# A change to a kernel

A Trainium2 kernel in raw Bass. Each change is traced through the code before it is run; then its result is given, and at the end why.

## The inputs

From the reference program:

~~~python
D_MODEL = 2048
BATCH = 1
SEQ = 512
DEPTH = 1
MEM_LEN = 256
HEAD_DIM = 128
N_CONV_GROUPS = 4
CONV_W = N_CONV_GROUPS * HEAD_DIM
CONV_K = 31
N_FOX_HEADS = 8
FOX_W = N_FOX_HEADS * HEAD_DIM
N_MEM_HEADS = 4
MEM_W = N_MEM_HEADS * HEAD_DIM
MIX_W = CONV_W + FOX_W + MEM_W
Q_BLOCK = 128
EPS = 1e-6
FORGET_BIAS_INIT = 2.0
SPLITS = (
    CONV_W,
    2 * CONV_W,
    3 * CONV_W,
    3 * CONV_W + FOX_W,
    3 * CONV_W + 2 * FOX_W,
    3 * CONV_W + 3 * FOX_W,
    3 * CONV_W + 3 * FOX_W + N_FOX_HEADS,
    3 * CONV_W + 4 * FOX_W + N_FOX_HEADS,
    3 * CONV_W + 4 * FOX_W + N_FOX_HEADS + MEM_W,
)
D_IN = 3 * CONV_W + 4 * FOX_W + N_FOX_HEADS + 2 * MEM_W
CHUNK = 64
MIX_WIDTH = D_MODEL
ATT_WIDTH = MIX_WIDTH // 2
HG_WIDTH = MIX_WIDTH - ATT_WIDTH
ATT_HEAD_DIM = 128
ATT_HEADS = ATT_WIDTH // ATT_HEAD_DIM
ATT_LEFT_CHUNKS = 8
ATT_BAND = ATT_LEFT_CHUNKS + 1
MAX_REL = 128
HG_EXPAND = 128
HG_HEADS = HG_WIDTH // HG_EXPAND
HG_KDIM = HG_EXPAND
def setup_inputs(seed=0):
    out = dict(first_inputs(seed))
    for name, value in second_inputs(seed + 1).items():
        if name != "x":
            out[name + "_2"] = value
    return out
def setup_inputs(seed=0):
    import zlib
    import numpy as np
    out = dict(_drawn_inputs(seed))
    spreads = {}
    factors = {'norm_g': 2.717,
     'mem_norm_g': 8.0,
     'b_f': 52.144,
     'conv_b': 7.751,
     'conv_ln_g': 5.496,
     'conv_ln_b': 8.0,
     'b_ada_2': 5.746,
     'q_norm_g_2': 8.0,
     'k_norm_g_2': 8.0,
     'rel_bias_2': 2.972,
     'lower_bounds_2': 2.842}
    for name, (base, spread) in spreads.items():
        noise = np.random.default_rng([zlib.crc32(name.encode()), seed]).standard_normal(out[name].shape)
        drawn = base * np.exp(spread * noise) if base else spread * noise
        out[name] = __import__('jax').numpy.asarray(drawn.astype(out[name].dtype))
    for name, factor in factors.items():
        out[name] = (out[name] * factor).astype(out[name].dtype)
    return out
~~~

## The kernel

This version passes the check below. Parts that the changes do not touch are left out, as marked.

~~~python
from contextlib import ExitStack
import concourse.bass as bass
from concourse import mybir
ALU = mybir.AluOpType
ACT = mybir.ActivationFunctionType
AX_X = mybir.AxisListType.X
F32 = mybir.dt.float32
F32R = mybir.dt.float32r
BF16 = mybir.dt.bfloat16
U16 = mybir.dt.uint16
P = 128
D = 2048
KT = D // P
S = 512
QT = S // P
MEM = 256
MT = MEM // P
CHUNK = 64
HCHUNK = P
NCH = S // HCHUNK
HALVES = (64, 32, 16, 8, 4, 2, 1)
NLEV = len(HALVES) + 1
# ... lines 23 to 27 left out
NATT = 8
# ... lines 29 to 38 left out
NEG = -1e30
# ... lines 40 to 73 left out
class Count:
    def __init__(self, sem, **per):
        self.sem, self.base, self.per = sem, {}, {}
        n = 0
        for name, (iters, _) in PHASES.items():
            self.base[name], self.per[name] = n, per.get(name, 0)
            n += iters * per.get(name, 0)
    def at(self, phase, i, k):
        return self.per[phase] * i + (1 + self.base[phase] + k)
class Order:
    def __init__(self, eng, sem):
        self.eng, self.sem, self.n = eng, sem, 0
    def step(self, ins):
        self.n += 1
        ins.then_inc(self.sem, 1)
    def settle(self):
        if self.n:
            self.eng.wait_ge(self.sem, self.n)
# ... lines 92 to 97 left out
def build(nc, wt, ada, bias, xT, memT, pw, cols_d, consts_d, starts_d, masks_d, spill, c_row, cum_rows, out):
    ctx = ExitStack()
    with ctx:
        def sb(name, shape, dt=F32, stack=ctx):
            return stack.enter_context(nc.sbuf_tensor(name, shape, dt))
        def sem(name):
            return ctx.enter_context(nc.semaphore(name))
# ... lines 105 to 111 left out
        w_hi = sb("w_hi", [P, 2, D], F32R)
# ... lines 113 to 120 stand in the diff
        whole = sb("whole", [P, 4])
        gall = sb("gall", [P, KT])
        hcol = sb("hcol", [P, 8, NHG])
        cn = sb("cn", [P, QT, NFOX])
        r1c = sb("r1c", [P, QT])
        stat = sb("stat", [P, 6, QT])
        ssq_a = sb("ssq_a", [P, S])
# ... lines 128 to 135 stand in the diff
        one_c, eps_c = col("one"), col("eps")
# ... lines 137 to 152 left out
        second = ExitStack()
# ... lines 154 to 159 stand in the diff
        hq, hk, stage2 = hqk[:, 0, :], hqk[:, 1, :], hqk
        hb = sb("hb", [P, S], F32, third)
        heb = sb("heb", [P, S], F32, third)
        hqd = sb("hqd", [P, S], F32, third)
        hkd = sb("hkd", [P, S], F32, third)
        hz = sb("hz", [P, 2, S], F32, third)
        hd = sb("hd", [P, 2, S], F32, third)
        hvT = sb("hvT", [P, S], F32, third)
# ... lines 168 to 173 stand in the diff
        ps_p = ctx.enter_context(nc.psum_tensor("ps_p", [P, 2, S], F32))
        ps_s = ctx.enter_context(nc.psum_tensor("ps_s", [P, 2, S], F32))
        ps_t = ctx.enter_context(nc.psum_tensor("ps_t", [P, 2, S], F32))
        ps_o = ctx.enter_context(nc.psum_tensor("ps_o", [P, S], F32))
        ps_x = ctx.enter_context(nc.psum_tensor("ps_x", [P, S], F32))
# ... lines 179 to 212 left out
        scores_full = Count(sem("scores_full"), memh=2, fox=4, att=4, hg=NLEV)
        scores_free = Count(sem("scores_free"), memh=2, fox=4, att=4, hg=NLEV)
# ... lines 215 to 231 left out
        side_in = Count(sem("side_in"), xnorm=2, cums=1, gate=2, att=2, hg=1)
# ... lines 233 to 248 left out
        norm2_tiles = Count(sem("norm2_tiles"), norm2=16)
# ... lines 250 to 255 stand in the diff
        decay_exp = Count(sem("decay_exp"), hg=1)
        level_diff = Count(sem("level_diff"), hg=NLEV)
        level_exps = Count(sem("level_exps"), hg=NLEV)
        query_ready = Count(sem("query_ready"), hg=1)
        level_in = Count(sem("level_in"), hg=NLEV)
# ... lines 261 to 268 left out
        credited = [w_hi_done, w_split, proj_done, *evac, moving, moving_hi] + [
            c.sem for c in (
                qk_ready, scores_full, scores_free, max_ready, exp_done, probs_ready, probsT_full,
# ... lines 272 to 278 stand in the diff
        CAUSAL_T = [0, 512, 896, 1152]
# ... lines 280 to 289 left out
        def slot(phase, j):
            return (TILE0[phase] + j) % 2
        def loop(eng, phase, body, peel=0, head=0, order=None):
            n = PHASES[phase][0]
            def once(i):
                if order is not None:
                    order.again()
                body(i)
                if order is not None:
                    order.settle()
            if order is not None:
                order.settle()
            for i in range(head):
                once(i)
            if n - peel - head > 1:
                with eng.Fori(head, n - peel) as i:
                    once(i)
            else:
                peel = n - head
            for i in range(n - peel, n):
                once(i)
# ... lines 311 to 377 left out
                sp.wait_ge(bias_used.sem, bias_used.at("att", i, 0))
# ... lines 379 to 387 left out
            sp.wait_ge(query_decayed.sem, query_decayed.at("hg", 7, 1))
# ... lines 389 to 401 left out
        def _(pe):
            mm = pe.matmul
            def project(phase, i, j, hi=act_hi, lo=act_lo, n=S, order=range(KT), hooks=None, use=None):
                s = slot(phase, j)
                pe.wait_ge(w_split, tile_no(phase, i, j) + 2)
                pe.wait_ge(evac[s], half(phase, i, j) + 1)
                for at, k in enumerate(order):
                    if use == "y":
                        pe.wait_ge(moving, 1 + KT + at + 1)
                    elif use == "h":
                        pe.wait_ge(h_odd, at // 2 + 1) if at % 2 else pe.wait_ge(moving, 1 + 2 * KT + at // 2 + 1)
                    elif use == "y2":
                        pe.wait_ge(moving, 1 + 2 * KT + KT // 2 + at + 1)
                    wh, wl = w_hi[:, s, k * P:(k + 1) * P], w_lo[:, s, k * P:(k + 1) * P]
                    o = ps_p[:, s, 0:n]
                    mm(o, wh, hi[:, k, 0:n], start=at == 0, stop=False)
                    mm(o, wh, lo[:, k, 0:n], start=False, stop=False)
                    last = mm(o, wl, hi[:, k, 0:n], start=False, stop=at == KT - 1)
                    if at == KT - 1:
                        last.then_inc(proj_done, 1)
                    if hooks and at in hooks:
                        hooks[at]()
            def side(phase, i, k, body):
                pe.wait_ge(side_free.sem, side_free.at(phase, i, k))
                body().then_inc(side_full.sem, 1)
            def turn_value(phase, i, k, src, n):
                def body():
                    pe.wait_ge(value_ready.sem, value_ready.at(phase, i, 1))
                    for t in range(n):
                        last = pe.transpose(ps_x[:, t * P:(t + 1) * P], src[:, t * P:(t + 1) * P], ident)
                    return last
                side(phase, i, k, body)
# ... lines 434 to 440 left out
            def x_sum():
                pe.wait_ge(s_const, 32)
                pe.wait_ge(side_in.sem, side_in.at("xnorm", 0, 2))
                mm(ps_x[:, :], ones, ssq_a[:, :], start=True, stop=False)
                return mm(ps_x[:, :], ones, r1[:, :], start=False, stop=True)
            def quad():
                banks = (ps_s[:, 0, :], ps_s[:, 1, :], ps_t[:, 0, :], ps_t[:, 1, :])
                for k in range(KT):
# ... lines 449 to 456 left out
                    for m in range(4):
                        c = slice((n * 4 + m) * P, (n * 4 + m + 1) * P)
                        wh, wl = w_hi[:, g % 2, c], w_lo[:, g % 2, c]
                        mm(banks[m], wh, act_hi[:, k, :], start=k == 0, stop=False)
                        mm(banks[m], wh, act_lo[:, k, :], start=False, stop=False)
                        last = mm(banks[m], wl, act_hi[:, k, :], start=False, stop=k == KT - 1)
# ... lines 463 to 465 left out
                            last.then_inc(quad_done, 1)
# ... lines 467 to 488 stand in the diff
                pe.wait_ge(probsT_ready.sem, probsT_ready.at(phase, i, max(j - 1, 0)))
                for t in range(j, QT):
# ... lines 491 to 527 left out
            def c_columns():
                pe.wait_ge(side_in.sem, side_in.at("cums", 0, 1))
# ... lines 530 to 532 left out
                for t in range(QT, 2 * QT):
                    last = pe.transpose(ps_x[:, t * NFOX:(t + 1) * NFOX], r1[0:NFOX, (t - QT) * P:(t - QT + 1) * P],
                                        ident[0:NFOX, 0:NFOX])
                return last
            side("cums", 0, 0, c_columns)
            def fox(i):
# ... lines 539 to 548 stand in the diff
                                            11: lambda: turn_probs("fox", i, 2, tp[:, 0, :]),
                                            12: lambda: turn_probs("fox", i, 3, tp[:, 0, :])})
                weigh("fox", i, 1, qkv[:, 3, :], tp[:, 1, :])
            loop(pe, "fox", fox)
            def channel_sum(k):
                def body():
                    pe.wait_ge(side_in.sem, side_in.at("gate", 0, k + 1))
# ... lines 556 to 577 left out
            def both_sums():
                pe.wait_ge(squares_added.sem, squares_added.at("out1", 7, 1))
                mm(ps_o[:, :], ones, ssq_b[:, :], start=True, stop=False)
                mm(ps_x[:, :], ones, ssq_a[:, :], start=True, stop=False)
                pe.wait_ge(squares_ready.sem, squares_ready.at("out1", 7, 4))
                mm(ps_o[:, :], ones, wk[:, 3, :], start=False, stop=True)
                return mm(ps_x[:, :], ones, wk[:, 1, :], start=False, stop=True)
            side("norm2", 0, 0, both_sums)
# ... lines 586 to 597 stand in the diff
                                            14: lambda: turn_probs("att", i, 2, tp2[:, 0, :]),
                                            15: lambda: turn_probs("att", i, 3, tp2[:, 0, :])})
                weigh("att", i, 3, qkv2[:, 3, :], tp2[:, 1, :])
            loop(pe, "att", att)
            def hg(i):
                def level(n):
                    def body():
                        pe.wait_ge(scores_free.sem, scores_free.at("hg", i, max(n - 1, 0)))
                        if n:
                            pe.wait_ge(level_in.sem, level_in.at("hg", i, n + 1))
                            left = right = hz[:, (n - 1) % 2, :]
                        else:
                            pe.wait_ge(query_ready.sem, query_ready.at("hg", i, 1))
                            left, right = hk, hq
                        for t in range(QT):
                            c = slice(t * P, (t + 1) * P)
                            moving, o = (right[:, c], ps_s[:, 0, c]) if n == 0 else (
                                right_halves(right[:, c], HALVES[n - 1]),
                                blocks(ps_s[:, n % 2, t * P // 2:(t + 1) * P // 2], HALVES[n - 1]))
                            last = mm(o, left[:, c], moving, start=True, stop=True, skip_group_check=True)
                        last.then_inc(scores_full.sem, 1)
                    return body
                def turn_keys():
                    pe.wait_ge(level_in.sem, level_in.at("hg", i, 1))
# ... lines 622 to 624 left out
                def chunk_states():
                    pe.wait_ge(side_free.sem, side_free.at("hg", i, 2))
                    pe.wait_ge(states_ready.sem, states_ready.at("hg", i, 0))
# ... lines 628 to 632 left out
                def within():
                    pe.wait_ge(heads_done.sem, heads_done.at("hg", i, 0))
                    pe.wait_ge(scores_masked.sem, scores_masked.at("hg", i, 1))
                    for t in range(QT):
                        mm(ps_o[:, t * P:(t + 1) * P], hvn[:, t, :], hA[:, t, :], start=t == 0, stop=False,
                           skip_group_check=True)
                def across():
                    pe.wait_ge(query_decayed.sem, query_decayed.at("hg", i, 1))
                    pe.wait_ge(states_ready.sem, states_ready.at("hg", i, 1))
                    for n in range(1, NCH):
                        c = slice(n * HCHUNK, (n + 1) * HCHUNK)
# ... lines 644 to 657 stand in the diff
            o = Order(act, own["act"])
            fn = act.activation
            act.preload_act_table_set("natural_log_exp_and_others")
            def split(phase, i, j, ahead=1):
                t = tile_no(phase, i, j) + ahead
                if isinstance(t, int) and t >= NTILES:
                    return
                s = (TILE0[phase] + j + ahead) % 2
                act.wait_ge(s_raw[s], 16 * (half(phase, i, j + ahead) + 1))
                act.wait_ge(proj_done, t if not isinstance(t, int) else max(t, 1))
                fn(w_hi[:, s, :], raw[:, s, :], ACT.Copy).then_inc(w_hi_done, 1)
# ... lines 669 to 681 left out
            def sigmoid(phase, i, j, k, src, dst):
                if src is None:
                    act.wait_ge(proj_done, tile_no(phase, i, j) + 2)
                    src = ps_p[:, slot(phase, j), :]
                else:
                    act.wait_ge(gate_in.sem, gate_in.at(phase, i, k))
                softplus(dst, src).then_inc(gate_soft.sem, 1)
# ... lines 689 to 692 left out
            def x_hi(g):
                for k in range(4 * g, 4 * g + 4):
                    if g == 0:
                        act.wait_ge(s_first[k], 16)
                        c = slice(k * S, (k + 1) * S)
                        fn(w_hi[:, 0, c], raw[:, 0, c], ACT.Copy).then_inc(first_hi, 1)
# ... lines 699 to 772 left out
            def memh(i):
# ... lines 774 to 778 left out
                for t in range(QT):
                    e = fn(tp[:, 0, t * MEM:(t + 1) * MEM], ps_s[:, t // 2, t % 2 * MEM:(t % 2 + 1) * MEM], ACT.Exp,
                           bias=stat[:, 1, t:t + 1], accum_out=stat[:, 2, t:t + 1])
# ... lines 782 to 807 left out
            def value_out(phase, i, j, dst):
                act.wait_ge(proj_done, tile_no(phase, i, j) + 2)
                o.step(fn(dst, ps_p[:, slot(phase, j), :], ACT.Copy))
                o.settle()
                act.sem_inc(evac[slot(phase, j)], 1)
                act.sem_inc(value_ready.sem, 1)
# ... lines 814 to 821 left out
                    exps("fox", i, t, tp[:, 0, :])
# ... lines 823 to 860 left out
            def y_hi(order_):
                for k in order_:
                    fn(act_hi[:, k, :], Y[:, k, :], ACT.Copy).then_inc(moving_hi, 1)
            act.wait_ge(proj_done, tile_no("out1", 0, 0) + 1)
            act.wait_ge(heads_done.sem, heads_done.at("fox", 7, 1))
# ... lines 866 to 871 left out
            def squares(i, j):
# ... lines 873 to 875 left out
                fn(wk[:, s, :], y, ACT.Square).then_inc(squares_ready.sem, 1)
# ... lines 877 to 889 left out
            rows(r1[:, :], ps_x[:, :], D, wk[:, 2, :]).then_inc(norm2_rows.sem, 1)
            act.wait_ge(norm2_mean.sem, norm2_mean.at("norm2", 0, 1))
            rows(wk[:, 2, :], wk[:, 3, :], D, wk[:, 2, :]).then_inc(norm2_rows.sem, 1)
            for k in range(KT):
                act.wait_ge(norm2_tiles.sem, norm2_tiles.at("norm2", 0, k + 1))
                h = h_ring[k % 2][k // 2 % 2]
                if k % 2 == 0:
                    fn(act_hi[:, k, :], h, ACT.Identity, bias=mod[:, k:k + 1]).then_inc(moving_hi, 1)
                else:
                    o.step(fn(h, h, ACT.Identity, bias=mod[:, k:k + 1]))
                    o.settle()
                    fn(act_hi[:, k, :], h, ACT.Copy).then_inc(h_full, 1)
            def att(i):
                def norm(j):
# ... lines 904 to 910 stand in the diff
                    o.settle()
                    act.sem_inc(side_free.sem, 1)
                    fn(wk[:, 1, :], wk[:, 1, :], ACT.Exp, scale=-0.5).then_inc(rms_rows.sem, 1)
# ... lines 914 to 921 left out
                    exps("att", i, t, tp2[:, 0, :])
                value_out("att", i, 2, qkv2[:, 2, :])
                split("att", i, 3)
                exps("att", i, 3, tp2[:, 0, :])
# ... lines 926 to 930 left out
            def hg(i):
                split("hg", i, 0)
                act.wait_ge(proj_done, tile_no("hg", i, 0) + 2)
                softplus(wk[:, 1, :], ps_p[:, slot("hg", 0), :]).then_inc(gate_soft.sem, 1)
                split("hg", i, 1)
                act.wait_ge(gate_log.sem, gate_log.at("hg", i, 1))
                act.wait_ge(level_in.sem, level_in.at("hg", i, 0))
                act.wait_ge(scores_full.sem, scores_full.at("hg", i, 0))
# ... lines 939 to 941 left out
                fn(hd[:, 0, :], wk[:, 0, :], ACT.Ln, scale=hcol[:, 1, bass.ds(i, 1)],
                   bias=hcol[:, 2, bass.ds(i, 1)]).then_inc(forget_log.sem, 1)
                act.wait_ge(decay_ready.sem, decay_ready.at("hg", i, 1))
                fn(heb[:, :], hb[:, :], ACT.Exp).then_inc(decay_exp.sem, 1)
                def level_exp(n):
                    act.wait_ge(level_diff.sem, level_diff.at("hg", i, n + 1))
                    d = hd[:, n % 2, :]
                    if n:
                        o.step(fn(d, d, ACT.Abs))
# ... lines 951 to 955 left out
                split("hg", i, 2)
# ... lines 957 to 968 stand in the diff
                o.settle()
                act.sem_inc(side_free.sem, 1)
                fn(ssq_a[:, :], ssq_a[:, :], ACT.Exp, scale=-0.5).then_inc(rms_rows.sem, 1)
            loop(act, "hg", hg, order=o)
            act.wait_ge(proj_done, tile_no("out2", 0, 0) + 1)
            for k in range(KT):
                if k == KT - 1:
                    act.wait_ge(heads_done.sem, heads_done.at("hg", 7, 1))
                elif k == 0:
                    act.wait_ge(heads_done.sem, heads_done.at("hg", 7, 0))
                fn(act_hi[:, k, :], Y[:, k, :], ACT.Copy).then_inc(moving_hi, 1)
# ... lines 980 to 984 left out
        def _(dve):
            o = Order(dve, own["dve"])
            tt, ts, stt = dve.tensor_tensor, dve.tensor_scalar, dve.scalar_tensor_tensor
            def do(ins):
                o.step(ins)
                o.settle()
            def split(phase, i, j, ahead=1):
                t = tile_no(phase, i, j) + ahead
                if isinstance(t, int) and t >= NTILES:
                    return
                s = (TILE0[phase] + j + ahead) % 2
                dve.wait_ge(w_hi_done, t + 2)
                tt(w_lo[:, s, :], raw[:, s, :], w_hi[:, s, :].bitcast(F32), ALU.subtract).then_inc(w_split, 1)
            def log_sigmoid(phase, i, j, k, dst):
                dve.wait_ge(gate_soft.sem, gate_soft.at(phase, i, k))
                stt(dst, ps_p[:, slot(phase, j), :], 0.0, dst, ALU.min, ALU.subtract).then_inc(gate_log.sem, 1)
# ... lines 1001 to 1003 left out
            def x_lo(g):
                for k in range(4 * g, 4 * g + 4):
# ... lines 1006 to 1011 left out
                    stt(act_lo[:, k, :], Y[:, k, :], col("norm_g", k), act_hi[:, k, :].bitcast(F32), ALU.mult,
                        ALU.subtract).then_inc(moving, 1)
# ... lines 1014 to 1017 left out
            def x_sums(g):
                for k in range(4 * g + 1, 4 * g + 4, 2):
# ... lines 1020 to 1025 left out
                    ins.then_inc(sq_y if k < KT - 1 else side_in.sem, 1)
# ... lines 1027 to 1030 left out
            def log_sigmoid_z(phase, i, k, z, dst):
                dve.wait_ge(gate_soft.sem, gate_soft.at(phase, i, k))
                stt(dst, z, 0.0, dst, ALU.min, ALU.subtract).then_inc(gate_log.sem, 1)
                dve.wait_ge(gate_sig.sem, gate_sig.at(phase, i, k))
            def mem_lows(g):
                for k in range(4 * g, 4 * g + 4):
                    dve.wait_ge(mem_high, k + 1)
                    dve.wait_ge(mem_sq, k + 1)
                    stt(mem_lo[:, k, :], mem_raw[:, k, :], col("mem_norm_g", k), mem_hi[:, k, :].bitcast(F32), ALU.mult,
                        ALU.subtract).then_inc(mem_split, 1)
# ... lines 1041 to 1050 left out
            x_sums(3)
            split("quad", 0, 3)
            do(dve.memset(upad[:, :, 0:TAPS - 1], 0.0))
            dve.wait_ge(s_const, 32)
            l0, l1 = col("lower_bounds_2", 0, 8), col("lower_bounds_2", 8, 8)
            do(tt(hcol[:, 0, :], l0, l1, ALU.max))
            do(tt(hcol[:, 3, :], l0, hcol[:, 0, :], ALU.subtract))
            tt(hcol[:, 4, :], l1, hcol[:, 0, :], ALU.subtract).then_inc(conv_in, 1)
            banks = (ps_s[:, 0, :], ps_s[:, 1, :], ps_t[:, 0, :], ps_t[:, 1, :])
# ... lines 1060 to 1070 left out
            def conv(i):
# ... lines 1072 to 1083 left out
                tt(upad[:, 2 + i, TAPS - 1:TAPS - 1 + S], ps_p[:, s1, :], wk[:, 0, :], ALU.mult).then_inc(evac[s1], 1)
# ... lines 1085 to 1087 left out
            dve.wait_ge(evac[slot("conv", 1)], half("conv", 1, 1) + 2)
# ... lines 1089 to 1139 left out
            def silu_z(phase, i, j, e, k=1):
# ... lines 1141 to 1143 left out
                dve.sem_inc(evac[slot(phase, j)], 1)
                log_sigmoid_z(phase, i, k, z, e)
                do(tt(wk[:, 3, :], z, e, ALU.mult))
            def silu_gate(phase, i, j, e, k=1):
                log_sigmoid(phase, i, j, k, e)
                do(tt(wk[:, 3, :], ps_p[:, slot(phase, j), :], e, ALU.mult))
                dve.sem_inc(evac[slot(phase, j)], 1)
            def memh(i):
# ... lines 1152 to 1158 left out
                dve.sem_inc(evac[slot("memh", 0)], 1)
# ... lines 1160 to 1177 left out
                tt(Y[:, 12 + i, :], ps_o[:, :], wk[:, 3, :], ALU.mult).then_inc(heads_done.sem, 1)
            loop(dve, "memh", memh, order=o)
            o.settle()
            o.again()
            def soft_in(phase, i, t, add):
                dve.wait_ge(scores_full.sem, scores_full.at(phase, i, t + 1))
                pr = (tp if phase == "fox" else tp2)[:, 0, :]
# ... lines 1185 to 1190 stand in the diff
                dve.wait_ge(exp_done.sem, exp_done.at(phase, i, t + 1))
# ... lines 1192 to 1195 left out
                if t < QT - 1:
# ... lines 1197 to 1202 left out
            def ada_step(phase, i, j):
                per, g0 = ADA_PER[phase], ADA_G0[phase]
                for n in range(sum(ADA_AT[phase][:j]), sum(ADA_AT[phase][:j + 1])):
                    w = ada_ring[:, n % 2, :]
                    dve.wait_ge(s_ada[n % 2], 8 * per * i + 16 * ((g0 + n) // 2 + 1))
                    dve.tensor_tensor_reduce(
                        out=w, in0=w, in1=c_all[:, n % 2 * ADA_PIECE:(n % 2 + 1) * ADA_PIECE], scale=1.0, scalar=0.0,
                        op0=ALU.mult, op1=ALU.add, accum_out=halves[:, n:n + 1]).then_inc(ada_used, 1)
# ... lines 1211 to 1220 left out
            def fox(i):
# ... lines 1222 to 1224 left out
                dve.wait_ge(proj_done, tile_no("fox", i, 0) + 2)
                do(stt(qkv[:, 0, :], ps_p[:, slot("fox", 0), :], SCALE, r1[:, :], ALU.mult, ALU.mult))
                dve.sem_inc(evac[slot("fox", 0)], 1)
# ... lines 1228 to 1231 left out
                dve.wait_ge(proj_done, tile_no("fox", i, 1) + 2)
                do(tt(qkv[:, 1, :], ps_p[:, slot("fox", 1), :], r1[:, :], ALU.mult))
                dve.sem_inc(evac[slot("fox", 1)], 1)
# ... lines 1235 to 1247 left out
                dve.wait_ge(heads_full.sem, heads_full.at("fox", i, 1))
# ... lines 1249 to 1335 left out
            tt(wk[:, 3, :], wk[:, 3, :], r1[:, :], ALU.mult).then_inc(norm2_mean.sem, 1)
            dve.wait_ge(norm2_rows.sem, norm2_rows.at("norm2", 0, 2))
            do(tt(wk[:, 2, :], wk[:, 2, :], r1[:, :], ALU.mult))
            def h_lo(k):
                dve.wait_ge(moving_hi, 1 + 2 * KT + k // 2 + 1)
                stt(act_lo[:, k, :], h_ring[0][k // 2 % 2], mod[:, k:k + 1], act_hi[:, k, :].bitcast(F32), ALU.add,
                    ALU.subtract).then_inc(moving, 1)
            for k in range(KT):
# ... lines 1344 to 1347 left out
                if k % 2:
# ... lines 1349 to 1354 stand in the diff
                    s = slot("att", j)
                    do(stt(qkv2[:, j, :], ps_p[:, s, :], gcol, wk[:, 1, :], ALU.mult, ALU.mult))
# ... lines 1357 to 1359 left out
                def add_bias(t, e):
                    w = P * (t + 1)
                    n = min(w, 2 * P)
                    if w > n:
# ... lines 1364 to 1371 stand in the diff
                for t in range(3):
# ... lines 1373 to 1377 left out
                dve.wait_ge(max_ready.sem, max_ready.at("att", i, 4))
                dve.sem_inc(bias_used.sem, 1)
# ... lines 1380 to 1382 left out
                dve.wait_ge(heads_full.sem, heads_full.at("att", i, 1))
                tt(Y[:, i, :], ps_o[:, :], wk[:, 3, :], ALU.mult).then_inc(heads_done.sem, 1)
# ... lines 1385 to 1389 left out
            def hg(i):
                s = slot("hg", 0)
                split("hg", i, 0)
                dve.wait_ge(gate_soft.sem, gate_soft.at("hg", i, 1))
# ... lines 1394 to 1399 left out
                dve.wait_ge(gate_sig.sem, gate_sig.at("hg", i, 1))
                do(ts(hk, hk, hcol[:, 1, bass.ds(i, 1)], None, ALU.mult))
                dve.wait_ge(forget_log.sem, forget_log.at("hg", i, 1))
                dve.tensor_tensor_scan(hb[:, :], starts[:, :], hd[:, 0, :], 0.0, ALU.mult, ALU.add).then_inc(decay_ready.sem, 1)
                dve.wait_ge(decay_ready.sem, decay_ready.at("hg", i, 1))
                def diff(n):
                    width, ref = (HCHUNK, HCHUNK - 1) if n == 0 else (2 * HALVES[n - 1], HALVES[n - 1] - 1)
                    if n >= 2:
                        dve.wait_ge(level_in.sem, level_in.at("hg", i, n - 1))
                    b = blocks(hb[:, :], width)
                    r = b[:, :, ref:ref + 1].broadcast_to([P, S // width, width])
                    tt(blocks(hd[:, n % 2, :], width), b, r, ALU.subtract).then_inc(level_diff.sem, 1)
# ... lines 1412 to 1419 left out
                def masked(n):
                    dve.wait_ge(scores_full.sem, scores_full.at("hg", i, n + 1))
                    o.note()
                    o.settle()
                    a, mask, b = hA[:, :, :], levels[:, n:n + 1, :], ps_s[:, 0, :].rearrange("p (t n) -> p t n", t=QT)
                    if n:
                        h = HALVES[n - 1]
                        a, mask = right_halves(a, h), right_halves(mask, h)
                        b = ps_s[:, n % 2, 0:S // 2].rearrange("p (t b n) -> p t b n", t=QT, n=h)
                    dve.copy_predicated(a, mask.broadcast_to(list(a.shape)), b).then_inc(scores_free.sem, 1)
                    dve.wait_ge(scores_free.sem, scores_free.at("hg", i, n + 1))
# ... lines 1431 to 1443 stand in the diff
                for n in range(1, NCH - 1):
                    if n == 1:
                        dve.wait_ge(kv_full.sem, kv_full.at("hg", i, 2))
                    last = n * HCHUNK + HCHUNK - 1
# ... lines 1448 to 1453 stand in the diff
                tt(Y[:, 8 + i, :], wk[:, 2, :], wk[:, 3, :], ALU.mult).then_inc(heads_done.sem, 1)
                dve.wait_ge(heads_done.sem, heads_done.at("hg", i, 1))
            loop(dve, "hg", hg, order=o)
            o.settle()
            o.again()
            for k in range(KT):
                dve.wait_ge(moving_hi, 1 + 2 * KT + KT // 2 + k + 1)
                tt(act_lo[:, k, :], Y[:, k, :], act_hi[:, k, :].bitcast(F32), ALU.subtract).then_inc(moving, 1)
# ... lines 1462 to 1477 left out
        def _(pool):
# ... lines 1479 to 1487 left out
            for k in range(0, KT, 2):
# ... lines 1489 to 1494 left out
                ins.then_inc(sq_x if k < KT - 2 else side_in.sem, 1)
# ... lines 1496 to 1525 left out
                    pool.wait_ge(level_exps.sem, level_exps.at("hg", i, n + 1))
                    if n == 0:
                        pool.wait_ge(side_full.sem, side_full.at("hg", i, 0))
# ... lines 1529 to 1531 left out
                        pool.wait_ge(query_ready.sem, query_ready.at("hg", i, 1))
# ... lines 1533 to 1535 left out
                        pool.wait_ge(scores_full.sem, scores_full.at("hg", i, n - 1))
# ... lines 1537 to 1542 left out
                pool.wait_ge(decay_exp.sem, decay_exp.at("hg", i, 1))
                pool.wait_ge(heads_full.sem, heads_full.at("hg", i, 0))
                tt(hqd[:, :], hq[:, :], heb[:, :], ALU.mult).then_inc(query_decayed.sem, 1)
            loop(pool, "hg", hg, order=o)
            pool.wait_ge(level_in.sem, level_in.at("hg", 7, NLEV))
# ... lines 1548 to 1553 left out
def kernel(**inputs):
# ... lines 1555 to 1571 left out
    AW = NATT * P
    second = [t + h * P for h in range(NATT) for t in (0, AW, 2 * AW, 3 * AW)]
# ... lines 1574 to 1600 left out
    n = np.arange(P)
    consts = np.zeros((P, CONSTS), np.float32)
    consts[:, 0:P] = 1.0
# ... lines 1604 to 1622 stand in the diff
    assert ada.shape[0] == ADA_PIECES
    arrays = {
        "wt": wt,
        "ada": ada,
        "bias": bias,
# ... lines 1628 to 1644 left out
~~~

## The check

Each version is built for the chip and then run in the instruction-level simulator with its race detector on. The run must end, and the outputs must be finite and agree with the reference within bounds. A version can fail by a data race, a semaphore race, a deadlock, NaN or inf, wrong values, a read of memory that it has not written, or a refusal by the build. The simulator fills memory that was never written with NaN and refuses most reads of bytes that still belong to an earlier tile.

## Change 1, to the kernel above

~~~diff
--- before.py
+++ after.py
@@ -113,8 +113,8 @@
         w_lo = sb("w_lo", [P, 2, D], F32R)
         cols = sb("cols", [P, NCOLS])
         consts = sb("consts", [P, CONSTS])
-        masks = sb("masks", [P, 3 + NLEV, P], BF16)
-        levels = masks[:, 3:3 + NLEV, :].bitcast(U16)
+        masks = sb("masks", [P, 1 + NLEV, P], BF16)
+        levels = masks[:, 1:1 + NLEV, :].bitcast(U16)
         mod = sb("mod", [P, 48])
         c_act = sb("c_act", [P, KT])
         halves = sb("halves", [P, 8])
@@ -128,8 +128,9 @@
         ssq_b = sb("ssq_b", [P, S])
         r1 = sb("r1", [P, S])
         wk = sb("wk", [P, 4, S])
+        ones_r = sb("ones_r", [P, P], F32R)
         ones, ident = consts[:, 0:P], consts[:, P:2 * P]
-        eye_b, causal_b, chunk_b = masks[:, 0, :], masks[:, 1, :], masks[:, 2, :]
+        causal_b = masks[:, 0, :]
         def col(name, k=0, n=1):
             return cols[:, COLS[name][0] + k:COLS[name][0] + k + n]
         h_ring = ((wk[:, 0, :], ssq_a[:, :]), (wk[:, 1, :], wk[:, 3, :]))
@@ -154,6 +155,8 @@
         qkv2 = sb("qkv2", [P, 4, S], F32, second)
         tp2 = sb("tp2", [P, 2, 1280], F32, second)
         bt = sb("bt", [P, 2 * P + 1], F32, second)
+        sq2_hi = sb("sq2_hi", [P, S], F32R, second)
+        sq2_lo = sb("sq2_lo", [P, S], F32R, second)
         second.close()
         third = ExitStack()
         hqk = sb("hqk", [P, 2, S], F32, third)
@@ -168,6 +171,8 @@
         hvn = sb("hvn", [P, QT, P], F32, third)
         hkn = sb("hkn", [P, QT, P], F32, third)
         hA = sb("hA", [P, QT, P], F32, third)
+        sq3_hi = sb("sq3_hi", [P, S], F32R, third)
+        sq3_lo = sb("sq3_lo", [P, S], F32R, third)
         hS = sb("hS", [P, NCH - 1, P], F32, third)
         starts = sb("starts", [P, S], F32, third)
         third.close()
@@ -250,6 +255,7 @@
         norm2_rows = Count(sem("norm2_rows"), norm2=3)
         norm2_mean = Count(sem("norm2_mean"), norm2=1)
         rms_rows = Count(sem("rms_rows"), att=2, hg=1)
+        squares_hi = Count(sem("squares_hi"), att=2, hg=1)
         bias_used = Count(sem("bias_used"), att=1)
         forget_log = Count(sem("forget_log"), hg=1)
         decay_ready = Count(sem("decay_ready"), hg=1)
@@ -272,7 +278,7 @@
                 probsT_ready, value_ready, heads_full, heads_done, gate_in, gate_soft, gate_log, gate_sig,
                 side_full, side_free, side_in, ln_ready, ln_soft, ln_log, ln_sig, pw_in, pw_full,
                 pw_done, squares_ready, squares_added, residual_tile, norm2_tiles, norm2_rows,
-                norm2_mean, rms_rows, bias_used, forget_log, decay_ready, decay_exp, level_diff,
+                norm2_mean, rms_rows, squares_hi, bias_used, forget_log, decay_ready, decay_exp, level_diff,
                 level_exps, query_ready, level_in, query_decayed, scores_masked, kv_full, states_ready)]
         own = {n: sem(f"own_{n}") for n in ("act", "dve", "pool")}
         CAUSAL = [128 * i * (i + 1) // 2 for i in range(QT)]
@@ -467,22 +473,21 @@
             def mem(i):
                 project("mem", i, 0, mem_hi, mem_lo, MEM)
                 project("mem", i, 1, mem_hi, mem_lo, MEM, hooks={15: lambda: turn_value("mem", i, 0, wk[:, 3, :], MT)})
-            def sum_rows(src, phase, i, k):
+            def sum_rows(hi, lo, phase, i, k):
                 def body():
                     pe.wait_ge(side_in.sem, side_in.at(phase, i, k + 1))
-                    return mm(ps_x[:, :], ones, src, start=True, stop=True)
+                    mm(ps_x[:, :], ones_r[:, :], hi, start=True, stop=False)
+                    return mm(ps_x[:, :], ones_r[:, :], lo, start=False, stop=True)
                 return body
             quad()
             loop(pe, "conv", lambda i: [project("conv", i, j) for j in range(2)])
             project("flog", 0, 0, hooks={8: lambda: side("msum", 0, 0, mem_sum)})
             loop(pe, "mem", mem, head=1)
-            def scores(phase, i, t, q, k, mask):
+            def scores(phase, i, t, q, k):
                 pe.wait_ge(qk_ready.sem, qk_ready.at(phase, i, 1))
                 pe.wait_ge(scores_free.sem, scores_free.at(phase, i, max(t - 1, 0)))
                 w = P * (t + 1)
-                mm(ps_s[:, t % 2, 0:w], q[:, t * P:(t + 1) * P], k[:, 0:w], start=True, stop=False,
-                   skip_group_check=True)
-                mm(ps_s[:, t % 2, w - P:w], eye_b, mask, start=False, stop=True,
+                mm(ps_s[:, t % 2, 0:w], q[:, t * P:(t + 1) * P], k[:, 0:w], start=True, stop=True,
                    skip_group_check=True).then_inc(scores_full.sem, 1)
             def turn_probs(phase, i, j, pr):
                 pe.wait_ge(probs_ready.sem, probs_ready.at(phase, i, 1))
@@ -539,10 +544,10 @@
                 q, k, v = qkv[:, 0, :], qkv[:, 1, :], qkv[:, 2, :]
                 project("fox", i, 0)
                 project("fox", i, 1)
-                project("fox", i, 2, hooks={7: lambda: scores("fox", i, 0, q, k, causal_b),
-                                            8: lambda: scores("fox", i, 1, q, k, causal_b),
-                                            10: lambda: scores("fox", i, 2, q, k, causal_b),
-                                            13: lambda: scores("fox", i, 3, q, k, causal_b)})
+                project("fox", i, 2, hooks={7: lambda: scores("fox", i, 0, q, k),
+                                            8: lambda: scores("fox", i, 1, q, k),
+                                            10: lambda: scores("fox", i, 2, q, k),
+                                            13: lambda: scores("fox", i, 3, q, k)})
                 project("fox", i, 3, hooks={4: lambda: turn_value("fox", i, 0, v, QT),
                                             8: lambda: turn_probs("fox", i, 0, tp[:, 0, :]),
                                             9: lambda: turn_probs("fox", i, 1, tp[:, 0, :]),
@@ -586,12 +591,12 @@
             def att(i):
                 q, k, v = qkv2[:, 0, :], qkv2[:, 1, :], qkv2[:, 2, :]
                 project("att", i, 0, use="h")
-                project("att", i, 1, hooks={4: lambda: side("att", i, 0, sum_rows(wk[:, 0, :], "att", i, 0))})
-                project("att", i, 2, hooks={4: lambda: side("att", i, 1, sum_rows(wk[:, 0, :], "att", i, 1)),
-                                            10: lambda: scores("att", i, 0, q, k, chunk_b),
-                                            11: lambda: scores("att", i, 1, q, k, chunk_b),
-                                            14: lambda: scores("att", i, 2, q, k, chunk_b)})
-                project("att", i, 3, hooks={1: lambda: scores("att", i, 3, q, k, chunk_b),
+                project("att", i, 1, hooks={4: lambda: side("att", i, 0, sum_rows(sq2_hi[:, :], sq2_lo[:, :], "att", i, 0))})
+                project("att", i, 2, hooks={4: lambda: side("att", i, 1, sum_rows(sq2_hi[:, :], sq2_lo[:, :], "att", i, 1)),
+                                            10: lambda: scores("att", i, 0, q, k),
+                                            11: lambda: scores("att", i, 1, q, k),
+                                            14: lambda: scores("att", i, 2, q, k)})
+                project("att", i, 3, hooks={1: lambda: scores("att", i, 3, q, k),
                                             4: lambda: turn_value("att", i, 2, v, QT),
                                             12: lambda: turn_probs("att", i, 0, tp2[:, 0, :]),
                                             13: lambda: turn_probs("att", i, 1, tp2[:, 0, :]),
@@ -644,14 +649,16 @@
                         last = mm(ps_o[:, c], hS[:, n - 1, :], hqd[:, c], start=False, stop=n == NCH - 1,
                                   skip_group_check=True)
                     last.then_inc(heads_full.sem, 1)
-                project("hg", i, 0)
+                def out_sum():
+                    side("hg", i, -1, sum_rows(sq3_hi[:, :], sq3_lo[:, :], "hg", i, -1))
+                project("hg", i, 0, hooks=None if isinstance(i, int) and i == 0 else {2: out_sum})
                 project("hg", i, 1, hooks={15: lambda: side("hg", i, 0, turn_keys)})
-                project("hg", i, 2, hooks={8: level(0), 9: level(1), 11: level(2), 13: level(3), 15: level(4)})
-                project("hg", i, 3, hooks={0: level(5), 2: level(6), 4: level(7),
-                                           5: lambda: turn_value("hg", i, 1, hvT[:, :], QT),
-                                           7: chunk_states, 10: within, 12: across})
-                side("hg", i, 2, sum_rows(wk[:, 0, :], "hg", i, 0))
-            loop(pe, "hg", hg)
+                project("hg", i, 2, hooks={10: level(0), 12: level(1), 14: level(2)})
+                project("hg", i, 3, hooks={0: level(3), 2: level(4), 4: level(5), 6: level(6), 8: level(7),
+                                           9: lambda: turn_value("hg", i, 1, hvT[:, :], QT),
+                                           11: chunk_states, 13: within, 15: across})
+            loop(pe, "hg", hg, head=1)
+            side("hg", 8, -1, sum_rows(sq3_hi[:, :], sq3_lo[:, :], "hg", 8, -1))
             loop(pe, "out2", lambda i: [project("out2", i, j, use="y2") for j in range(2)])
         @block.scalar
         def _(act):
@@ -904,7 +911,9 @@
                     act.wait_ge(proj_done, tile_no("att", i, j) + 2)
                     if j == 0:
                         act.wait_ge(heads_done.sem, heads_done.at("att", i, 0))
-                    fn(wk[:, 0, :], ps_p[:, slot("att", j), :], ACT.Square).then_inc(side_in.sem, 1)
+                    o.step(fn(wk[:, 0, :], ps_p[:, slot("att", j), :], ACT.Square))
+                    o.settle()
+                    fn(sq2_hi[:, :], wk[:, 0, :], ACT.Copy).then_inc(squares_hi.sem, 1)
                 def norm_rows(j):
                     act.wait_ge(side_full.sem, side_full.at("att", i, j + 1))
                     o.step(fn(wk[:, 1, :], ps_x[:, :], ACT.Ln, scale=1.0 / P, bias=eps_c))
@@ -957,12 +966,15 @@
                 act.wait_ge(side_full.sem, side_full.at("hg", i, 1))
                 fn(hkn[:, :, :].rearrange("p t d -> p (t d)"), ps_x[:, :], ACT.Copy).then_inc(side_free.sem, 1)
                 for n in range(3, NLEV):
+                    if n == NLEV - 2:
+                        value_out("hg", i, 2, hvT[:, :])
                     level_exp(n)
-                value_out("hg", i, 2, hvT[:, :])
                 split("hg", i, 3)
                 value_turned("hg", i, 2, hvn[:, :, :].rearrange("p t d -> p (t d)"))
                 act.wait_ge(heads_full.sem, heads_full.at("hg", i, 1))
-                fn(wk[:, 0, :], ps_o[:, :], ACT.Square).then_inc(side_in.sem, 1)
+                o.step(fn(wk[:, 0, :], ps_o[:, :], ACT.Square))
+                o.settle()
+                fn(sq3_hi[:, :], wk[:, 0, :], ACT.Copy).then_inc(squares_hi.sem, 1)
                 sigmoid("hg", i, 3, 3, None, wk[:, 2, :])
                 act.wait_ge(side_full.sem, side_full.at("hg", i, 3))
                 o.step(fn(ssq_a[:, :], ps_x[:, :], ACT.Ln, scale=1.0 / P, bias=eps_c))
@@ -1185,6 +1197,8 @@
                 e = pr[:, CAUSAL[t]:CAUSAL[t] + P * (t + 1)]
                 add(t, e).then_inc(scores_free.sem, 1)
                 dve.wait_ge(scores_free.sem, scores_free.at(phase, i, t + 1))
+                if phase == "fox":
+                    do(tt(e[:, P * t:P * (t + 1)], e[:, P * t:P * (t + 1)], causal_b, ALU.add))
                 do(dve.reduce_max(stat[:, 0, t:t + 1], e, AX_X))
                 ts(stat[:, 1, t:t + 1], stat[:, 0, t:t + 1], -1.0, None, ALU.mult).then_inc(max_ready.sem, 1)
             def soft_out(phase, i, t):
@@ -1349,6 +1363,9 @@
                     h_lo(k - 1)
             for j in range(2):
                 dve.wait_ge(s_store[j], 16 * 8)
+            def square_lo(phase, i, j, hi, lo):
+                dve.wait_ge(squares_hi.sem, squares_hi.at(phase, i, j + 1))
+                tt(lo, wk[:, 0, :], hi.bitcast(F32), ALU.subtract).then_inc(side_in.sem, 1)
             def att(i):
                 def normed(j, gcol):
                     dve.wait_ge(rms_rows.sem, rms_rows.at("att", i, j + 1))
@@ -1364,8 +1381,10 @@
                         o.step(ts(e[:, 0:w - n], ps_s[:, t % 2, 0:w - n], bt[:, 2 * P:2 * P + 1], None, ALU.add))
                     return tt(e[:, w - n:w], ps_s[:, t % 2, w - n:w], bt[:, 2 * P - n:2 * P], ALU.add)
                 split("att", i, 0)
+                square_lo("att", i, 0, sq2_hi[:, :], sq2_lo[:, :])
                 split("att", i, 1)
                 normed(0, hcol[:, 6, 0:1])
+                square_lo("att", i, 1, sq2_hi[:, :], sq2_lo[:, :])
                 split("att", i, 2)
                 normed(1, col("k_norm_g_2"))
                 dve.wait_ge(s_bias, 16 * i + 16)
@@ -1431,13 +1450,13 @@
                 masked(0)
                 for n in range(3, NLEV):
                     diff(n)
-                    if n == 4:
+                    if n == 3:
                         split("hg", i, 2)
                     masked(n - 2)
+                split("hg", i, 3)
                 masked(NLEV - 2)
                 masked(NLEV - 1)
                 dve.sem_inc(scores_masked.sem, 1)
-                split("hg", i, 3)
                 dve.wait_ge(decay_exp.sem, decay_exp.at("hg", i, 1))
                 dve.wait_ge(kv_full.sem, kv_full.at("hg", i, 1))
                 do(dve.tensor_copy(hS[:, 0, :], ps_t[:, 0, 0:P]))
@@ -1448,6 +1467,7 @@
                     do(stt(hS[:, n, :], hS[:, n - 1, :], heb[:, last:last + 1],
                            ps_t[:, n % 2, n // 2 * P:(n // 2 + 1) * P], ALU.mult, ALU.add))
                 dve.sem_inc(states_ready.sem, 1)
+                square_lo("hg", i, 0, sq3_hi[:, :], sq3_lo[:, :])
                 silu_gate("hg", i, 3, wk[:, 2, :], 3)
                 dve.wait_ge(rms_rows.sem, rms_rows.at("hg", i, 1))
                 do(stt(wk[:, 2, :], ps_o[:, :], col("hg_norm_g_2"), ssq_a[:, :], ALU.mult, ALU.mult))
@@ -1604,19 +1624,18 @@
     consts[:, P:2 * P] = np.eye(P)
     starts = np.zeros((P, S), np.float32)
     starts[:, :] = (np.arange(S) % HCHUNK != 0)[None, :]
-    masks = np.zeros((P, 3 + NLEV, P), np.float32)
-    masks[:, 0] = np.eye(P)
-    masks[:, 1] = np.where(n[None, :] > n[:, None], NEG, 0.0)
-    masks[:, 2] = np.where(n[None, :] // CHUNK > n[:, None] // CHUNK, NEG, 0.0)
-    masks[:, 3] = np.eye(P)
+    masks = np.zeros((P, 1 + NLEV, P), np.float32)
+    masks[:, 0] = np.where(n[None, :] > n[:, None], NEG, 0.0)
+    masks[:, 1] = np.eye(P)
     for m, h in enumerate(HALVES):
         s, t = n[:, None], n[None, :]
-        masks[:, m + 4] = (s // (2 * h) == t // (2 * h)) & (s % (2 * h) < h) & (t % (2 * h) >= h)
+        masks[:, m + 2] = (s // (2 * h) == t // (2 * h)) & (s % (2 * h) < h) & (t % (2 * h) >= h)
     masks = masks.astype(_mybir.dt.np(BF16))
     rel = a["rel_bias_2"][0]
     dist = P + n[:, None] - np.arange(2 * P)[None, :]
     bias = np.empty((NATT, P, 2 * P + 1), np.float32)
     bias[:, :, 0:2 * P] = rel[:, np.minimum(dist, P) + P]
+    bias[:, :, P:2 * P] = np.where(n[None, :] // CHUNK > n[:, None] // CHUNK, np.float32(NEG), bias[:, :, P:2 * P])
     bias[:, :, 2 * P] = rel[:, 2 * P][:, None]
     ada = a["w_ada_2"][0].reshape(KT, P, 48, P).transpose(2, 3, 1, 0).reshape(48, P, 2, ADA_PIECE)
     ada = ada.transpose(0, 2, 1, 3).reshape(-1, P, ADA_PIECE)
~~~

### Trace

**Step 1. The hunks, in order.**
- 113: `masks` shrinks from 3+NLEV to 1+NLEV planes. With NLEV = 8 that is 11 to 9 planes of 256 B. `levels` starts at plane 1.
- 128: new SBUF tensor `ones_r`, [128, 128] F32R, 512 B per partition. `eye_b` and `chunk_b` go; `causal_b` is plane 0.
- 154, 168: `sq2_hi`/`sq2_lo` in `second`, `sq3_hi`/`sq3_lo` in `third`, 2 KiB each.
- 250, 272: new counter `squares_hi` (att=2, hg=1), added to the credited list.
- 467: `sum_rows` becomes two matmuls on `ps_x` with stationary `ones_r`; `scores` becomes one matmul.
- 539, 586: callers of `scores` and `sum_rows`.
- 644: the hg sum moves into the next head's projection; level hooks move later; head=1; a trailing `side("hg", 8, -1, ...)`.
- 904, 957: ACT squares into `wk[:, 0]`, then copies to the hi tile; `value_out` moves before `level_exp(6)`.
- 1185: DVE adds `causal_b` for fox.
- 1349, 1364, 1448: `square_lo`.
- 1431: DVE splits move.
- 1604: host masks repacked; chunk mask folded into `bias`.

**Step 2. Mask planes.** Does the host layout match the views? Host plane 0 is causal, plane 1 the identity, and planes m+2 for m = 0..6 reach 8. `levels` = planes 1..8, so level 0 is the identity and level n is HALVES[n-1]. It matches. The last host index, 8, is inside 9 planes.

**Step 3. Removed mask matmuls.** Fox: after `add(t, e)`, DVE waits `scores_free.at(phase, i, t + 1)` before touching `e[:, P*t:P*(t+1)]`. For t=0 that is columns 0..127; for t=3, 384..511 of a 512-wide `e`. The add is settled by `do` before `reduce_max`. Operands are F32 and BF16 in SBUF, and DVE converts on load. Att: the diagonal tile is always the last 128 columns. At t=0, n=128 and `bt[:, 2*P-n:2*P]` is columns 128..255; at t=3, n=256 and its last half is also 128..255. The host writes NEG exactly there. Scores now have start and stop on one matmul covering width w, at most 512 fp32, one bank. That closes.

**Step 4. `ones_r`: who writes it?** The reads are:
`mm(ps_x[:, :], ones_r[:, :], hi, start=True, stop=False)` and the same with `lo`. The creation is `ones_r = sb("ones_r", [P, P], F32R)`. `ones` is a different tensor's slice, `consts[:, 0:P]`, filled from the host array `consts[:, 0:P] = 1.0`. `ones_r` is not a view of it. A write would have to be an added line, since the name is born in this diff. The ACT hunks add copies only to `sq2_hi` and `sq3_hi`; DVE adds `square_lo` and the causal add; no Pool or SP hunk exists. Every hunk is printed, so there is no memset, copy or DMA into `ones_r` under this name. Could another tensor's bytes cover it? It is allocated in `ctx`, outside the closed `second` and `third` stacks, so it keeps its own 512 bytes. No slice of `wk`, its neighbour, reaches beyond [P, 4, S] in the printed lines.

**Step 5. Following the read.** First trip: att i=0. ACT squares `ps_p[:, slot("att", 0)]`, copies to `sq2_hi` and increments `squares_hi`. DVE waits `squares_hi.at("att", 0, 1)`, writes `sq2_lo`, increments `side_in`. PE, at hook 4 of `project("att", 0, 1)`, waits `side_in.at("att", 0, 1)` and loads `ones_r`. Nothing ever wrote those bytes, so they hold the simulator's NaN fill. The read is on every schedule. Its sum would go through `Ln` and `Exp` into `wk[:, 1]`, then into q and k.

**Step 6. Does something stop the run earlier?** The new tiles add 4 KiB to each overlaid region and `ones_r` cancels the mask saving of 512 B; the other region and the total stand in lines left out, so a space refusal cannot be settled. The matmul operands are both F32R and write fp32 to one bank, legal by the printed dtypes. The first two att operands, hi and lo, are written as F32R by ACT and DVE. Other uses of `eye_b` would be in lines left out; the diff shows none remaining.

**Step 7. att ordering.** ACT's second square overwrites `wk[:, 0]`, which DVE reads in `square_lo`. `norm_rows(0)` waits `side_full` 1, which follows `side_in`, which follows DVE's subtract. Where `norm(1)` stands relative to it is in lines left out, though PE's earlier read of `wk[:, 0]` had the same need. DVE runs `split 0`, `square_lo 0`, `split 1`, `normed(0)`, `square_lo 1`, so PE's projection 1 has its weights before hook 4. No cycle is visible.

**Step 8. hg ordering.** Head i's sum now uses `at("hg", i+1, -1)` = 3(i+1)+base = `at("hg", i, 2)`, the old number, and for `side_in` (one per head) likewise `at("hg", i+1, 0)` = `at("hg", i, 1)`. Head 0 has no hook because `head=1` peels an int 0; the trailing call with 8 serves head 7. Does projection (i+1, 0) need anything behind the sum? It needs `w_split` from `split("hg", i, 3)`, issued on DVE before `masked(6)`, and `evac` of tile (i, 2), given by the moved `value_out`. Both precede the rms wait. 

**Step 9. Moved DVE splits.** `split("hg", i, 2)` at n=3 waits ACT's hi copy, which follows `level_exp(2)` and tile (i, 1); neither needs `masked(1)`. PE level(2) waits one freed score, `masked(0)`, already past. `split("hg", i, 3)` waits `level_exp(7)`, whose `diff(7)` is done, and tile (i, 2), whose hooks stop at level(2). Masked 0..5 are done before it, so level(6), which waits on six freed scores... corrected: it waits on `at(.., 5)`, is served too; level(7) waits on masked(5) at most. No deadlock.

**Step 10. Weighing.** Masks, counters and hook moves hold on the printed lines. The certain fault is the never-written `ones_r` read at att head 0, present on every schedule. The unseen space total ranks below it. Forecast: the run stops at the read of never-written SBUF by the first `sum_rows` matmul; NaN in the outputs is the same fault seen later.

Verdict before the run: it reads memory that it has not written, or goes out of bounds (chance of passing: 3 in 100).

### Result

The version read memory that it had not written, or went out of bounds.

~~~text
RuntimeError: Attempt to read data for sbuf tensor ones_r (id: 30) accessed memory that's uninitialized
~~~

## Trying a fix

Steps 4 and 5 found this fault. The message's `ones_r` is the stationary operand of the first `sum_rows` matmul; its `id: 30` only labels that tensor. A copy from the loaded `ones`, settled on DVE before any `side_in` increment of `att`, supplies the missing write.

~~~diff
--- before.py
+++ after.py
@@ -1065,4 +1065,5 @@
             do(dve.memset(upad[:, :, 0:TAPS - 1], 0.0))
             dve.wait_ge(s_const, 32)
+            do(dve.tensor_copy(ones_r[:, :], ones))
             l0, l1 = col("lower_bounds_2", 0, 8), col("lower_bounds_2", 8, 8)
             do(tt(hcol[:, 0, :], l0, l1, ALU.max))
~~~

DVE has already waited for `s_const` 32, so `ones` is loaded. `do` settles all 128 columns before DVE reaches `square_lo`, whose `side_in` increment PE awaits. No semaphore or allocation is added, and 1.0 converts exactly to F32R. The remaining risk is a second fault in the overlaid regions `second` and `third`, whose shifted tensors depend on waits in lines left out, or in the moved hg work. Chance of passing: 82 in 100.

The patched version passed the check.

The pass confirms that the missing write was the only fault the check could see; it says nothing of a chip, where the patched version was not run. The patch cures the fault: `ones_r` now holds ones, settled on DVE before `square_lo` lets PE read. It gives up no part of the change, only adding one settled DVE copy.

## Why change 1 failed

The rule is that every byte is written before it is read, and it comes from the check's description. Before the change `sum_rows` used `ones`, a slice of `consts` loaded from the host array, so no compute engine had to write it; a new tensor of the same meaning inherits nothing. A chip would be harmed too: by the code nothing puts ones there, so the sums would use leftover bytes (not run).

The trace in hindsight. The forecast was right, and by the right cause. Step 4 decided it by asking who writes `ones_r` and going through the added lines; step 5 placed the first read. Step 9 passes through "six freed scores" for level(6) and replaces it there: with one credit, `at("hg", i, 5)` means five freed in this head, and level(7) needs six, masked 0 to 5. Step 6 left the space total open; the run reached a read, so the build accepted it. Steps 7 to 9 rested partly on left-out lines, such as where `norm(1)` stands and the three side transfers per hg head. The patched version, which adds only the settled copy, shows in the simulator that they raise no reported race or deadlock.

To carry over. When a change adds a tensor, even a constant beside an older one that holds the same values, find the writes that cover every byte its readers take, and what orders those writes before the reads.
